# A change to a kernel

A Trainium2 kernel in raw Bass. Each change is traced through the code before it is run; then its result is given, and at the end why.

## The inputs

From the reference program:

~~~python
D_MODEL = 1024
BATCH = 1
SEQ = 512
DEPTH = 2
GRID_W = 64
CTX_LEN = 256
N_EVEN = (DEPTH + 1) // 2
N_ODD = DEPTH // 2
EPS = 1e-6
ML_HEADS = 4
ML_DK = 64
ML_DV = 128
ML_CHUNK = 64
SC_WIDTH = D_MODEL // 2
CONV_K = 3
HYB_SIZES = (ML_HEADS * ML_DK, ML_HEADS * ML_DK, ML_HEADS * ML_DV, ML_HEADS * ML_DV, 4 * ML_HEADS, SC_WIDTH, SC_WIDTH, SC_WIDTH)
HYB_IN = sum(HYB_SIZES)
HYB_OUT = ML_HEADS * ML_DV + SC_WIDTH
ATT_HEADS = 16
KV_HEADS = 4
HEAD_DIM = 64
ATT_IN = (ATT_HEADS + 2 * KV_HEADS) * HEAD_DIM
Q_BLOCK = 128
ROPE_THETA = 10000.0
MLP_HIDDEN = 4 * D_MODEL
MEM_LEN = 256
ROPE_THETA_2 = 500000.0
MLA_HEADS = 8
MLA_NOPE = 64
MLA_ROPE = 32
MLA_V = 64
MLA_Q_LORA = 384
MLA_KV_LORA = 256
DIFF_HEADS = 8
DIFF_D = 64
DIFF_ROT = DIFF_D // 4
MEM_HEADS = 4
MEM_HD = 128
N_BRANCH = 3
D_FF = 4 * D_MODEL
DEEPNORM_ALPHA = (2 * DEPTH) ** 0.25
DEEPNORM_BETA = (8 * DEPTH) ** -0.25
LN_EPS = 1e-5
MLA_OUT = MLA_HEADS * MLA_V
DIFF_QK = DIFF_HEADS * 2 * DIFF_D
def setup_inputs(seed=0):
    out = dict(first_inputs(seed))
    for name, value in second_inputs(seed + 1).items():
        if name != "x":
            out[name + "_2"] = value
    return out
def setup_inputs(seed=0):
    import zlib
    import numpy as np
    out = dict(_drawn_inputs(seed))
    spreads = {}
    factors = {'mlstm_norm_g': 5.931,
     'q_norm_g': 8.0,
     'k_norm_g': 8.0,
     'b_gate_2': 8.0,
     'mla_q_norm_2': 8.0,
     'mla_kv_norm_2': 8.0,
     'mla_w_uq_2': 3.527,
     'diff_lambda_2': 5.394,
     'diff_subln_2': 8.0}
    for name, (base, spread) in spreads.items():
        noise = np.random.default_rng([zlib.crc32(name.encode()), seed]).standard_normal(out[name].shape)
        drawn = base * np.exp(spread * noise) if base else spread * noise
        out[name] = __import__('jax').numpy.asarray(drawn.astype(out[name].dtype))
    for name, factor in factors.items():
        out[name] = (out[name] * factor).astype(out[name].dtype)
    return out
~~~

## The kernel

This version passes the check below. Parts that the changes do not touch are left out, as marked.

~~~python
from contextlib import ExitStack, contextmanager
import concourse.bass as bass
from concourse import mybir
F32, F32R, I32 = mybir.dt.float32, mybir.dt.float32r, mybir.dt.int32
ACT, ALU, AXX, AXXY = mybir.ActivationFunctionType, mybir.AluOpType, mybir.AxisListType.X, mybir.AxisListType.XY
P = 128
D, KT = 1024, 8
CTX, SEQ = 256, 512
TOK = CTX + SEQ
HALF = TOK // 2
X0 = CTX
EPS, LN_EPS = 1e-6, 1e-5
# ... lines 13 to 26 left out
    def next(self, n=1):
        self.k += n
        return self.base + self.k
# ... lines 30 to 34 left out
        self.scored, self.exps_done, self.maxima_ready, self.combined = Count(), Count(), Count(), Count()
        self.high_done, self.low_ready, self.raw_done, self.turned_ready = Count(), Count(), Count(), Count()
        self.operands_ready, self.values_ready = Count(), Count()
# ... lines 38 to 47 left out
    def __init__(self, done, entered, free=None):
        self.done, self.entered, self.free = done, entered, free
        self.at, self.count, self.uses = 0, Count(), [Count() for _ in range(4)]
# ... lines 51 to 67 left out
def repeat(eng, trips, tiles, n_tiles, counts=(), chain=None):
# ... lines 69 to 77 left out
    tiles.at = 0
    eng.sem_inc(tiles.entered, 1)
    with eng.Fori(0, trips) as i:
# ... lines 81 to 83 left out
        if chain:
            eng.wait_ge(chain[0], chain[1].base + chain[1].k)
            assert chain[1].k < chain[2], chain[1].k
            eng.sem_inc(chain[0], chain[2] - chain[1].k)
# ... lines 88 to 90 left out
    tiles.at = 0
    for (c, s), (b, k) in zip(pairs, starts):
        c.base, c.k = b, k + trips * s
def build(nc, a, out, n_blocks, extra):
    with ExitStack() as ctx:
# ... lines 96 to 99 left out
        psum = ctx.enter_context(nc.psum_tensor("psum", [P, 8, 512], F32))
        X = sb("X", [P, KT, TOK])
        Hh, Hl = sb("Hh", [P, KT, TOK], F32R), sb("Hl", [P, KT, TOK], F32R)
        Gh, Gl = sb("Gh", [P, KT, TOK], F32R), sb("Gl", [P, KT, TOK], F32R)
        raw = sb("raw", [P, 2, WORDS])
        Wh, Wl = sb("Wh", [P, 2, WORDS], F32R), sb("Wl", [P, 2, WORDS], F32R)
        M = sb("M", [P, 4096])
        hand = sb("hand", [P, 2, 512])
        Ph, Pl = sb("Ph", [P, 2, 512], F32R), sb("Pl", [P, 2, 512], F32R)
        Qh, Ql = sb("Qh", [P, 512], F32R), sb("Ql", [P, 512], F32R)
        Kh, Kl = sb("Kh", [P, TOK], F32R), sb("Kl", [P, TOK], F32R)
        Vh, Vl = sb("Vh", [P, 6, P], F32R), sb("Vl", [P, 6, P], F32R)
        diag = sb("diag", [P, 4, P])
        S0, S1 = sb("S0", [P, 512]), sb("S1", [P, 512])
# ... lines 114 to 134 left out
        bank_free = [sem(f"bank_free{b}") for b in range(4)]
# ... lines 136 to 138 left out
        for_pe, for_act = sem("for_pe"), sem("for_act")
# ... lines 140 to 146 left out
        scored, exps_done, maxima_ready, combined = sem("scored"), sem("exps_done"), sem("maxima_ready"), sem("combined")
        high_done, low_ready, raw_done, turned_ready = sem("high_done"), sem("low_ready"), sem("raw_done"), sem("turned_ready")
        operands_ready, values_ready = sem("operands_ready"), sem("values_ready")
# ... lines 150 to 193 left out
        def _(pool):
            pool.sem_inc(w_low, 2)
            with pool.Fori(0, n_blocks // 2) as i:
                for s in range(2):
                    pool.wait_ge(w_high, 2 * i + s + 1)
                    for q in range(4):
                        c = slice(q * WORDS // 4, (q + 1) * WORDS // 4)
                        last = pool.tensor_tensor(Wl[:, s, c], raw[:, s, c], Wh[:, s, c].bitcast(F32), ALU.subtract)
# ... lines 202 to 209 left out
    at = 0
# ... lines 211 to 217 left out
        lo, hi = max(t0, p0), min(t0 + n, p0 + pn)
# ... lines 219 to 227 left out
def latent_scratch(v):
    M = v["M"]
# ... lines 230 to 236 left out
def norm_scratch(v, at):
    M = v["M"]
# ... lines 239 to 251 left out
def act_program(nc, block, v, n_blocks, extra):
    X, M, hand, raw, Wh, psum, vec, lvec, sc, tab = (v[n] for n in ("X", "M", "hand", "raw", "Wh", "psum", "vec", "lvec", "sc", "tab"))
    S0, S1, D32 = v["S0"], v["S1"], v["D32"]
    handed, hand_free, a_chain, for_act = v["handed"], v["hand_free"], v["a_chain"], v["for_act"]
    @block.scalar
    def _(act):
# ... lines 258 to 309 left out
        def shifted_layer_norm(bcol, residual):
# ... lines 311 to 314 left out
            for k in range(KT):
                act.wait_ge(for_act, wants.next())
                bias = v["lvec"][:, bcol + k:bcol + k + 1]
                act.activation(v["Hh"][:, k, X0:TOK], scaled[k % 4], ACT.Identity, bias=bias).then_inc(handed, 1)
# ... lines 319 to 323 left out
        def shifted_rms(segs, layer, which, at=1024):
# ... lines 325 to 358 left out
        act.sem_inc(hand_free, 2)
# ... lines 360 to 377 left out
        for h in range(ML_HEADS):
            point = used_beside_ada(2, point)
            point = used_beside_ada(2, point)
            for group, n in ((0, CTX), (1, SEQ)):
                tiles.skip(2)
                for kt, dirs in ML_KEYS[group]:
                    act.wait_ge(for_act, wants.next())
                    for d in dirs:
                        lo, hi, dg = ml_range(group, kt, d)
                        S, j = (S0, 0) if d == "f" else (S1, 1)
                        bias = dict(bias=v["acol"][:, j, kt, h:h + 1])
# ... lines 389 to 419 left out
        diff_counts = DiffCounts()
# ... lines 421 to 436 left out
        act.sem_inc(v["exps_done"], 2)
# ... lines 438 to 443 left out
def second_act(act, v, tiles, used, used_centred, give, from_bank, loop, l, mlp, shifted_layer_norm, wants,
               next_weights, diff_counts):
    lvec, sc, psum = v["lvec"], v["sc"], v["psum"]
    def gate_from(b, i, m):
        at = LVEC["b_gate"] + i * KT + m
        from_bank(b, SEQ, ACT.Sigmoid, bias=lvec[:, at:at + 1])
    def gate(i, m):
# ... lines 451 to 475 left out
    from_bank(tiles.look(act), 4, ACT.Sqrt, scale=1.0 / 256, bias=sc[:, 60:61])
# ... lines 477 to 487 left out
    memory_act(act, v, tiles, next_weights, gate, diff_counts)
# ... lines 489 to 495 left out
def attention_views(v):
    flat = v["stage"].rearrange("p s c -> p (s c)")
    exps = [flat[:, 1536 * s:1536 * (s + 1)] for s in range(2)]
    k32, k2 = v["tab"][:, 0:TOK], v["tab"][:, TOK:2 * TOK]
    M = v["M"]
    q_raw, q_sq = ([M[:, (t + j) * SEQ:(t + j + 1) * SEQ] for j in range(2)] for t in (2, 4))
    v_raw = M[:, 6 * SEQ:6 * SEQ + TOK]
    soft = v["ada_sum"][:, 0, :]
    root_q = [[soft[:, 20 + 16 * p + 8 * t:28 + 16 * p + 8 * t] for t in range(2)] for p in range(2)]
    return exps, k32, k2, q_raw, q_sq, v_raw, soft[:, 12:14], soft[:, 14:16], soft[:, 16:18], soft[:, 52:66], root_q
def key_rows(wide, narrow, i, qt):
    q = slice(qt % 2 * P, (qt % 2 + 1) * P)
    return wide[:, 4 * i:4 * i + 4, q] if i < 2 else narrow[:].rearrange("p k (a q) -> p (k a) q", a=2)[:, :, q]
def attention_act(act, v, tiles, next_weights, counts):
    psum, vec = v["psum"], v["vec"]
# ... lines 511 to 519 stand in the diff
    def high_weights(u):
        for i in range(3):
            b = tiles.look(act)
            act.activation(key_rows(Gh, Ph, i, u % 4), psum[:, b, :].rearrange("p (k q) -> p k q", q=P),
                           ACT.Copy).then_inc(v["high_done"], 1)
    def high_output(g, t, half):
        b = tiles.look(act)
        mine, q = slice(64 * (g % 2), 64 * (g % 2) + 64), slice(X0 + 256 * half, X0 + 256 * half + 256)
        for a in range(2):
            act.activation(Gh[64 * a:64 * a + 64, 2 * g + t, q], psum[mine, b, 256 * a:256 * a + 256],
                           ACT.Copy).then_inc(v["high_done"], 1)
    def keys():
        for j in range(2):
            b = tiles.look(act)
            c = slice(j * HALF, (j + 1) * HALF)
            act.activation(k32[:, c], psum[:, b, 0:HALF], ACT.Copy)
            act.activation(k2[:, c], psum[:, b, 0:HALF], ACT.Square).then_inc(v["raw_done"], 1)
        next_weights()
    def queries(t):
        b = tiles.look(act)
        act.activation(q_raw[t], psum[:, b, :], ACT.Copy, scale=vec[:, VEC["qg"]:VEC["qg"] + 1])
# ... lines 541 to 547 left out
    def root(n):
        b = tiles.look(act)
        act.activation(roots[:, 0:n], psum[:, b, 0:n], ACT.Sqrt, scale=1.0 / 64, bias=v["sc"][:, 60:61]).then_inc(v["roots_done"], 1)
    def high_keys():
        act.activation(Kh[:], k32, ACT.Copy).then_inc(v["high_done"], 1)
    def high_queries(t):
        act.activation(Qh[:], q_raw[t], ACT.Copy).then_inc(v["high_done"], 1)
# ... lines 555 to 610 left out
def latent_act(act, v, tiles, from_bank, next_weights, gate_from, gate, counts):
    psum, X, stage, soft, S0 = (v[n] for n in ("psum", "X", "stage", "soft", "S0"))
    root_q = latent_scratch(v)[4]
    Hh, Gh, Kh, Qh, Vh = (v[n] for n in ("Hh", "Gh", "Kh", "Qh", "Vh"))
    def exps(n):
        s, j = n % 3, n % 2
        act.wait_ge(v["maxima_ready"], counts.maxima_ready.next())
# ... lines 618 to 624 left out
    def keys_and_raw_values(head):
        b = tiles.look(act)
        r = 4 + 2 * (head % 2)
        act.activation(Kh[0:64, 0:SEQ], psum[0:64, b, :], ACT.Copy).then_inc(v["high_done"], 1)
        act.activation(X[:, r:r + 2, 0:CTX], psum[:, b, :].rearrange("p (a t) -> p a t", t=CTX), ACT.Copy).then_inc(v["raw_done"], 1)
    def high_queries():
        act.wait_ge(v["turned_ready"], counts.turned_ready.next())
        act.activation(Qh[0:96, :], S0[0:96, :], ACT.Copy).then_inc(v["high_done"], 1)
# ... lines 633 to 639 left out
    def high_output(head):
        b = tiles.look(act)
        rows = slice(64 * (head % 2), 64 * (head % 2) + 64)
        act.activation(Gh[rows, head // 2, X0:TOK], psum[64:128, b, :], ACT.Copy).then_inc(v["high_done"], 1)
# ... lines 644 to 654 left out
    from_bank(tiles.look(act), 4, ACT.Sqrt, scale=1.0 / 384, bias=v["sc"][:, 60:61])
# ... lines 656 to 661 left out
        more, before = h < 7, h > 0
# ... lines 663 to 676 left out
        for qt in range(4):
# ... lines 678 to 687 left out
def diff_act(act, v, tiles, next_weights, gate_from, counts):
    psum, X, stage, soft, S0, S1 = (v[n] for n in ("psum", "X", "stage", "soft", "S0", "S1"))
    Hh, Gh, Kh, Qh, Vh = (v[n] for n in ("Hh", "Gh", "Kh", "Qh", "Vh"))
    def halves(x):
        return x.rearrange("p (a t) -> p a t", t=CTX)
    def exps(n):
        s, j = n % 3, n % 2
        act.wait_ge(v["maxima_ready"], counts.maxima_ready.next())
        for c in range(2):
            last = act.activation(stage[:, s, c * SEQ:(c + 1) * SEQ], psum[:, 4 + 2 * j + c, :], ACT.Exp,
                                  bias=soft[:, 4 * j + c:4 * j + c + 1], accum_out=soft[:, 4 * j + 2 + c:4 * j + 3 + c])
        last.then_inc(v["exps_done"], 1)
    def take_raw(c, scale=1.0):
        b = tiles.look(act)
        act.activation(X[:, 2 * c:2 * c + 2, 0:CTX], halves(psum[:, b, :]), ACT.Copy, scale=scale).then_inc(v["raw_done"], 1)
# ... lines 703 to 707 left out
    def high_turned(c):
        act.wait_ge(v["turned_ready"], counts.turned_ready.next())
        act.activation(halves((Qh[:], Kh[:, 0:SEQ])[c]), X[:, 2 * c:2 * c + 2, 0:CTX], ACT.Copy).then_inc(v["high_done"], 1)
# ... lines 711 to 714 left out
        act.activation(X[:, tile, 0:CTX], psum[:, b, 0:CTX], ACT.Copy).then_inc(v["raw_done"], 1)
        next_weights()
    def high_memory():
        act.activation(halves(Qh[:]), X[:, 0:2, 0:CTX], ACT.Copy).then_inc(v["high_done"], 1)
        act.activation(Kh[:, 0:CTX], X[:, 2, 0:CTX], ACT.Copy).then_inc(v["high_done"], 1)
    def output():
        b = tiles.look(act)
        act.activation(S0[:], psum[:, b, :], ACT.Copy)
        act.activation(S1[:], psum[:, b, :], ACT.Square).then_inc(v["output_done"], 1)
    def roots():
        b = tiles.look(act)
        act.activation(soft[:, 8:12], psum[:, b, 0:4], ACT.Sqrt, scale=1.0 / P, bias=v["sc"][:, 61:62]).then_inc(v["roots_done"], 1)
    def high_output(head):
        act.wait_ge(v["scaled"], counts.scaled.next())
        act.activation(Gh[:, head, X0:TOK], S0[:], ACT.Copy).then_inc(v["high_done"], 1)
    for h in range(8):
        more, before = h < 7, h > 0
# ... lines 732 to 774 left out
def memory_act(act, v, tiles, next_weights, gate, counts):
    psum, X, stage, soft, sc = (v[n] for n in ("psum", "X", "stage", "soft", "sc"))
    Hh, Gh, Kh, Qh, Vh = (v[n] for n in ("Hh", "Gh", "Kh", "Qh", "Vh"))
    def exps(h):
        for i in range(2):
            act.wait_ge(v["maxima_ready"], counts.maxima_ready.next())
            for a in range(2):
                c, q = 4 * (h % 2) + 2 * i + a, 2 * i + a
                last = act.activation(stage[:, h % 3, q * CTX:(q + 1) * CTX], psum[:, 4 + 2 * (h % 2) + i, a * CTX:(a + 1) * CTX], ACT.Exp,
                                      bias=soft[:, c:c + 1], accum_out=sc[:, 20 + c:21 + c])
# ... lines 785 to 787 left out
    def high_queries():
        b = tiles.look(act)
        act.activation(Qh[:], psum[:, b, :], ACT.Copy, scale=P ** -0.5).then_inc(v["high_done"], 1)
# ... lines 791 to 825 left out
def pe_program(nc, block, v, n_blocks):
    Hh, Hl, Gh, Gl, Wh, Wl = (v[n] for n in ("Hh", "Hl", "Gh", "Gl", "Wh", "Wl"))
    Ph, Pl, Qh, Ql, Kh, Kl, Vh, Vl = (v[n] for n in ("Ph", "Pl", "Qh", "Ql", "Kh", "Kl", "Vh", "Vl"))
    psum, S0, S1, M, tab, diag, onesr = (v[n] for n in ("psum", "S0", "S1", "M", "tab", "diag", "onesr"))
    ones, bones, ident, rot0, rot1, rot2 = (v[n] for n in ("ones", "bones", "ident", "rot0", "rot1", "rot2"))
    @block.tensor
    def _(pe):
        tiles = Tiles(v["tile_done"], v["loops_entered"], v["bank_free"])
        n_block, low, ready, acc = [0], Count(2), Count(), Count()
        p_slot = [0]
        def weights(width=P):
            s = n_block[0] % 2
            n_block[0] += 1
            pe.wait_ge(v["w_low"], low.next())
# ... lines 840 to 877 left out
        H, G = (Hh, Hl), (Gh, Gl)
# ... lines 879 to 882 left out
        def spread(bank, diag):
            wait_ready()
            pe.matmul(psum[:, bank, :], ones, diag, start=True, stop=True).then_inc(v["spread_done"], 1)
# ... lines 886 to 891 left out
        def layer_stats():
# ... lines 893 to 896 left out
            column_sums(b, 4, S1).then_inc(v["tile_done"], 1)
# ... lines 898 to 900 left out
        def rms_stats(segs, at=1024):
# ... lines 902 to 941 left out
        def ada_products(q):
            b = tiles.take(pe)
            for j in range(2):
# ... lines 945 to 954 left out
                for k in range(KT):
                    rows = slice(32 * (k % 4), 32 * (k % 4) + 32)
# ... lines 957 to 990 left out
        for h in range(ML_HEADS):
# ... lines 992 to 1003 left out
            for group, g0, n in ((0, 0, CTX), (1, X0, SEQ)):
# ... lines 1005 to 1009 left out
                total = sum(len(dirs) for _, dirs in steps)
                pe.wait_ge(v["acc_free"], acc.next())
                def values(kt, d, count):
# ... lines 1013 to 1017 left out
                    c, first, last = slice(lo, hi), d not in started, count
# ... lines 1019 to 1021 left out
                    pe.matmul(psum[:, 6 + j, c], onesr[:], Pl[:, s, c], start=False, stop=last).then_inc(v["acc_done"], 1)
# ... lines 1023 to 1052 left out
        diff_counts = DiffCounts()
# ... lines 1054 to 1095 left out
def attention_pe(pe, v, tiles, weights, project, project_first, mm3, exact, counts):
    psum, hand, ident, ones, bones, rot0 = (v[n] for n in ("psum", "hand", "ident", "ones", "bones", "rot0"))
    H, G, Ph, Pl = (v["Hh"], v["Hl"]), (v["Gh"], v["Gl"]), v["Ph"], v["Pl"]
    Qh, Ql, Kh, Kl, Vh, Vl = (v[n] for n in ("Qh", "Ql", "Kh", "Kl", "Vh", "Vl"))
    exp, k32, k2, q_raw, q_sq, v_raw = attention_views(v)[:6]
    keys_scaled = Count()
    def scores(g, u):
# ... lines 1103 to 1105 left out
        if u % 4 == 0:
            pe.wait_ge(v["operands_ready"], counts.operands_ready.next())
        for c in range(2):
            k = slice(c * HALF, (c + 1) * HALF)
            for i, (x, y) in enumerate(((Qh, Kh), (Qh, Kl), (Ql, Kh))):
                for a in range(2):
                    rows = slice(64 * a, 64 * a + 64)
                    mm = pe.matmul(psum[:, 4 + 2 * a + c, 0:HALF], x[rows, q], y[rows, k], start=i == 0, stop=i == 2)
                    if i == 2:
                        mm.then_inc(v["scored"], 1)
    def turned_weights(u):
        for i in range(3):
            b = tiles.take(pe)
            if i == 0:
                pe.wait_ge(v["combined"], counts.combined.next(2))
# ... lines 1121 to 1130 left out
        dst = psum[:, b, :].rearrange("p (a q) -> p a q", a=2)
# ... lines 1132 to 1145 left out
        at = 0
# ... lines 1147 to 1150 left out
        for qt in range(4):
# ... lines 1152 to 1216 left out
def latent_pe(pe, v, tiles, weights, project, mm3, exact, cq, n_block, query_sums, counts):
    psum, X, stage, S0, ident, rot1 = (v[n] for n in ("psum", "X", "stage", "S0", "ident", "rot1"))
    Hh, Hl, Qh, Ql, Kh, Kl, Vh, Vl = (v[n] for n in ("Hh", "Hl", "Qh", "Ql", "Kh", "Kl", "Vh", "Vl"))
    Ph, Pl, Wh, Wl = (v[n] for n in ("Ph", "Pl", "Wh", "Wl"))
    def scores(n):
        j = n % 2
        pe.wait_ge(v["exps_done"], counts.exps_done.next())
        for c in range(2):
            q = slice((2 * j + c) * P, (2 * j + c + 1) * P)
            mm3(psum[:, 4 + 2 * j + c, :], (Qh[0:96, q], Ql[0:96, q]), (Kh[0:96, 0:SEQ], Kl[0:96, 0:SEQ]),
                True, True).then_inc(v["scored"], 1)
# ... lines 1228 to 1247 left out
        for tt in range(4):
            mm = pe.transpose(psum[:, b, tt * P:(tt + 1) * P], X[:, 4 + 2 * (head % 2) + tt // 2, tt % 2 * P:(tt % 2 + 1) * P], ident)
        mm.then_inc(v["tile_done"], 1)
    def turned_weights(n):
        for c in range(2):
            b = tiles.take(pe)
            pe.wait_ge(v["combined"], counts.combined.next())
# ... lines 1255 to 1262 left out
        dst = psum[:, b, :].rearrange("p (a t) -> p a t", a=2)
# ... lines 1264 to 1275 left out
    for h in range(8):
        more, before = h < 7, h > 0
        pe.wait_ge(v["operands_ready"], counts.operands_ready.next())
# ... lines 1279 to 1301 left out
def diff_pe(pe, v, tiles, weights, project, mm3, exact, counts):
    psum, X, stage, S1, diag = (v[n] for n in ("psum", "X", "stage", "S1", "diag"))
    Hh, Hl, Qh, Ql, Kh, Kl, Vh, Vl = (v[n] for n in ("Hh", "Hl", "Qh", "Ql", "Kh", "Kl", "Vh", "Vl"))
    ones, ident, rot2 = v["ones"], v["ident"], v["rot2"]
    def scores(n):
        j, q = n % 2, slice(n % 4 * P, (n % 4 + 1) * P)
        pe.wait_ge(v["exps_done"], counts.exps_done.next())
        for i, (x, y) in enumerate(((Qh, Kh), (Qh, Kl), (Ql, Kh))):
            for c in range(2):
                rows = slice(64 * c, 64 * c + 64)
                mm = pe.matmul(psum[:, 4 + 2 * j + c, :], x[rows, q], y[rows, 0:SEQ], start=i == 0, stop=i == 2)
                if i == 2:
                    mm.then_inc(v["scored"], 1)
    def turned_weights(n, b=None):
        b = tiles.take(pe) if b is None else b
        pe.wait_ge(v["combined"], counts.combined.next())
# ... lines 1318 to 1326 left out
        for tt in range(4):
# ... lines 1328 to 1333 left out
        dst = psum[:, b, :].rearrange("p (a t) -> p a t", a=2)
# ... lines 1335 to 1340 left out
        for qt in range(4):
# ... lines 1342 to 1348 left out
    def values_around(n):
        (turned, turned_use), (b, use) = tiles.reserve(), tiles.reserve()
        pe.wait_ge(v["bank_free"][b], use)
        w = weights()
        for k in range(KT):
            if k == KT // 2:
                pe.wait_ge(v["bank_free"][turned], turned_use)
# ... lines 1356 to 1363 left out
        for tt in range(2):
# ... lines 1365 to 1372 left out
    for h in range(8):
        more, before = h < 7, h > 0
        pe.wait_ge(v["operands_ready"], counts.operands_ready.next())
# ... lines 1376 to 1403 left out
def memory_pe(pe, v, tiles, weights, project, mm3, counts):
    psum, X, stage, ident = (v[n] for n in ("psum", "X", "stage", "ident"))
    H, G = (v["Hh"], v["Hl"]), (v["Gh"], v["Gl"])
    Qh, Ql, Kh, Kl, Vh, Vl = (v[n] for n in ("Qh", "Ql", "Kh", "Kl", "Vh", "Vl"))
    def scores(h):
        pe.wait_ge(v["operands_ready"], counts.operands_ready.next())
        pe.wait_ge(v["exps_done"], counts.exps_done.next())
        for i in range(2):
# ... lines 1412 to 1414 left out
            mm.then_inc(v["scored"], 1)
    def turned_weights(h):
        for i in range(2):
            b = tiles.take(pe)
            pe.wait_ge(v["combined"], counts.combined.next(2))
# ... lines 1420 to 1428 left out
        dst = psum[:, b, :].rearrange("p (a t) -> p a t", a=2)
# ... lines 1430 to 1436 left out
        for tt in range(2):
# ... lines 1438 to 1456 left out
def branch(pe, tools, H, G, paired, between=None):
    tiles, weights, project, wait_ready, mm3, psum, tile_done = tools
    for m in range(0, KT, 2):
        begun = m == 0 and between
# ... lines 1461 to 1465 left out
        if begun:
# ... lines 1467 to 1469 left out
            def half(w, j):
# ... lines 1471 to 1492 left out
def dve_program(nc, block, v, a, out):
    X, M, tab, hand, psum, S0, S1 = (v[n] for n in ("X", "M", "tab", "hand", "psum", "S0", "S1"))
    Hh, Hl, Gh, Gl, Kh, Kl, Qh, Ql, Vh, Vl, Ph, Pl = (v[n] for n in ("Hh", "Hl", "Gh", "Gl", "Kh", "Kl", "Qh", "Ql", "Vh", "Vl", "Ph", "Pl"))
# ... lines 1496 to 1499 left out
    def _(dve):
# ... lines 1501 to 1504 left out
        def do(ins):
            ins.then_inc(chain_sem, 1)
            dve.wait_ge(chain_sem, chain.next())
        def tt(dst, x, y, op):
            do(dve.tensor_tensor(dst, x, y, op))
        def ts(dst, x, s0, op0, s1=None, op1=None):
            do(dve.tensor_scalar(dst, x, s0, s1, op0, op1) if op1 else dve.tensor_scalar(dst, x, s0, None, op0))
        def stt(dst, x, s, y, op0, op1):
            do(dve.scalar_tensor_tensor(out=dst, in0=x, scalar=s, in1=y, op0=op0, op1=op1))
        def cp(dst, x):
            do(dve.tensor_copy(dst, x))
        def split(hi, lo, x):
            cp(hi, x)
            tt(lo, x, hi.bitcast(F32), ALU.subtract)
        def split_to(hi, lo, x):
            ts(hi, x, 1.0, ALU.mult)
            tt(lo, x, hi.bitcast(F32), ALU.subtract)
# ... lines 1522 to 1524 left out
            slot[0] += 1
            return hand[p, s, 0:n]
        def give_back():
            dve.sem_inc(v["hand_free"], 1)
        def look():
            b = tiles.look(dve)
# ... lines 1531 to 1536 stand in the diff
            dve.sem_inc(v["for_act"], 1)
        def loop(trips, n_tiles, n_hand, n_pv=0, links=512, more=()):
            return repeat(dve, trips, tiles, n_tiles, [(took, n_hand), (pv, n_pv)] + list(more), (chain_sem, chain, links))
        def rstd_of(dst, n, p=slice(0, P)):
            do(dve.reciprocal(dst, take(n, p)))
            give_back()
        def bank_rstd(dst, n):
# ... lines 1544 to 1546 left out
        def add_squares(k, segs):
            for S, (t0, n) in zip((S0, S1), segs):
# ... lines 1549 to 1554 left out
        def rms(segs, layer, which, at=1024):
# ... lines 1556 to 1704 left out
        dve.sem_inc(v["acc_done"], 2)
        dve.sem_inc(v["acc_free"], 1)
# ... lines 1707 to 1719 left out
        def sum_ada(q):
# ... lines 1721 to 1723 left out
            dve.sem_inc(v["ada_summed"], 1)
# ... lines 1725 to 1781 left out
        for h in range(ML_HEADS):
# ... lines 1783 to 1799 left out
            for group, g0, n in ((0, 0, CTX), (1, X0, SEQ)):
# ... lines 1801 to 1833 left out
                dve.sem_inc(v["acc_free"], 1)
# ... lines 1835 to 1857 left out
            for j, (t0_, n) in enumerate(ALL_SEGS):
                b = look()
                for lo, hi, c in parts_of(t0_, n):
                    off = 1 if c == 1 else 3
                    tt(cu[:, lo + off:hi + off], psum[:, b, lo - t0_:hi - t0_], (S0, S1)[j][:, lo - t0_:hi - t0_], ALU.mult)
# ... lines 1863 to 1865 left out
            for p0, pn, c in PARTS:
# ... lines 1867 to 1869 left out
                ts(yy, cu[:, off - 1:off - 1 + pn], w[0], ALU.mult)
                stt(yy, cu[:, off:off + pn], w[1], yy, ALU.mult, ALU.add)
                stt(yy, cu[:, off + 1:off + 1 + pn], w[2], yy, ALU.mult, ALU.add)
            for t0_, n in ALL_SEGS:
# ... lines 1874 to 1877 left out
                split(Gh[:, 4 + h, t0_:t0_ + n], Gl[:, 4 + h, t0_:t0_ + n], yy)
                ada(point)
                point += 1
        for_pe()
        add_gated_squared(ALL_SEGS, 2)
        rms(ALL_SEGS, 0, 1)
        mlp(ALL_SEGS, 5)
        add_gated_squared(ALL_SEGS, 5)
# ... lines 1886 to 1892 stand in the diff
            ang, q = v["stage"][:, j, 0:SEQ], v["stage"][:, j, SEQ:2 * SEQ]
            ts(ang, M[:, 512:1024], vec[:, VEC["inv"] + j:VEC["inv"] + j + 1], ALU.mult)
            ts(q, ang, 1.0 / TWO_PI, ALU.mult)
            ts(q, q, ROUND, ALU.add)
            ts(q, q, ROUND, ALU.subtract)
        def reduced(j):
            ang, q = v["stage"][:, j, 0:SEQ], v["stage"][:, j, SEQ:2 * SEQ]
            for part in TWO_PI_PARTS:
                stt(ang, q, -part, ang, ALU.mult, ALU.add)
            ts(ang, ang, PI_BELOW, ALU.min, -PI_BELOW, ALU.max)
            for_act()
        def quarter_turned(j):
            ang = v["stage"][:, j, 0:SEQ]
            dve.wait_ge(v["sines"], 2 * j + 1)
            stt(ang, ang, -1.0, ang, ALU.mult, ALU.max)
            ts(ang, ang, -1.0, ALU.mult, TWO_PI / 4, ALU.add)
            for_act()
        def signed(j):
            sine = tab[:, (2 * j + 1) * SEQ:(2 * j + 2) * SEQ]
            ts(sine, sine, vec[:, VEC["sign"] + j:VEC["sign"] + j + 1], ALU.mult)
# ... lines 1913 to 1939 left out
        dve.sem_inc(v["layer_used"], 1)
        diff_counts.exps_done.next(2)
        with loop(2, SECOND_TILES, 192 + 2 * KT - 72 - 32 + 3 - 8, 0, links=8192, more=diff_counts.per_layer("dve") + [(spread, 7)]) as l:
            dve.wait_ge(v["layer_loaded"], 64 + 16 * l)
            kv, kv_sq, q_sq, kv_diag, root_q, root_kv = latent_scratch(v)
            cosM, sinM, cosD, sinD = (tab[:, t * SEQ:(t + 1) * SEQ] for t in range(4))
            neg_lam, gain = sc[:, 18:19], sc[:, 19:20]
# ... lines 1947 to 2002 left out
            def gate(b=None):
# ... lines 2004 to 2007 left out
            def branch(n, begun, beside=None):
                for m in range(0, KT, 2):
                    es = begun if m == 0 else None
                    if not es:
                        gates = [look(), look()]
                    for j in range(2):
# ... lines 2014 to 2018 left out
                        else:
                            tt(S0[:], psum[:, b, :], e, ALU.mult)
                            tt(dst, dst, S0[:], ALU.add)
                        give_back()
                        free(b)
                        if not es:
# ... lines 2025 to 2034 stand in the diff
            for m in range(KT):
                split(Gh[:, m, X0:TOK], Gl[:, m, X0:TOK], M[:, m * SEQ:(m + 1) * SEQ])
                for_pe()
            for m in range(KT):
                b = look()
                stt(X[:, m, X0:TOK], X[:, m, X0:TOK], ALPHA, psum[:, b, :], ALU.mult, ALU.add)
                free(b)
                centred_sums(m)
            layer_norm(LVEC["ln1_g"], LVEC["ln1_b"], True)
            mlp(X_SEGS, None)
            for m in range(KT):
                add_gated(m, X_SEGS, None)
# ... lines 2047 to 2053 stand in the diff
    cosA, sinA = M[:, 0:SEQ], M[:, SEQ:2 * SEQ]
# ... lines 2055 to 2090 stand in the diff
            dve.wait_ge(v["raw_done"], counts.raw_done.next())
            free(b)
    def inverse_roots(g, t):
        b = look()
        dve.wait_ge(v["roots_done"], counts.roots_done.next())
        free(b)
        n = 14 if t == 0 else 8
        do(dve.reciprocal(roots[:, 0:n], roots[:, 0:n]))
        ts(root_q[g % 2][t], roots[:, n - 8:n], 64 ** -0.5, ALU.mult)
        if t == 0:
            dve.tensor_tensor(diag, ident.unsqueeze(1).broadcast_to([P, 6, P]), roots[:, 0:6].unsqueeze(2).broadcast_to([P, 6, P]),
                              ALU.mult).then_inc(v["diag_ready"], 1)
    def scale_keys():
        for j in range(2):
            b = look()
            k = k32[:, j * HALF:(j + 1) * HALF]
            stt(k, k, vec[:, VEC["kg"]:VEC["kg"] + 1], psum[:, b, 0:HALF], ALU.mult, ALU.mult)
            free(b)
# ... lines 2109 to 2125 stand in the diff
            high()
            tt(Vl[:, c:c + n, :], psum[:, b, 0:n * P].rearrange("p (k d) -> p k d", d=P), Vh[:, c:c + n, :].bitcast(F32), ALU.subtract)
            free(b)
        dve.sem_inc(v["values_ready"], 1)
    raw_taken(2)
    raw_taken()
# ... lines 2132 to 2135 left out
    turn(k32[:, X0:TOK])
    turn(q_raw[0])
    dve.sem_inc(v["turned_ready"], 1)
    inverse_roots(0, 1)
    low_keys()
    low_queries(0)
    low_values()
    for g in range(4):
        more = g < 3
        for u in range(8):
# ... lines 2146 to 2160 left out
            if u == 0:
                turn(q_raw[1])
# ... lines 2163 to 2166 left out
            if more:
# ... lines 2168 to 2174 left out
                if u == 5:
                    turn(k32[:, X0:TOK])
                if u == 6:
                    turn(q_raw[0])
                    inverse_roots(g + 1, 1)
                    if g == 1:
# ... lines 2181 to 2187 stand in the diff
    sinM, cosM, sinD, cosD = tables
    def maxima(n):
        j = n % 2
        dve.wait_ge(v["scored"], counts.scored.next(2))
        largest = soft[:, 4 * j:4 * j + 2]
        do(dve.tensor_reduce(largest, psum[:, 4 + 2 * j:6 + 2 * j, :], AXX, ALU.max, negate=True))
        dve.tensor_tensor(largest, largest, root_q[:, 2 * j:2 * j + 2], ALU.mult).then_inc(v["maxima_ready"], 1)
    def divide(n):
# ... lines 2196 to 2198 left out
        do(dve.reciprocal(over, over))
        for c in range(2):
            e = stage[:, s, c * SEQ:(c + 1) * SEQ]
            dve.tensor_scalar(e, e, over[:, c:c + 1], None, ALU.mult).then_inc(v["combined"], 1)
    def high():
        dve.wait_ge(v["high_done"], counts.high_done.next())
    def raw_done():
        dve.wait_ge(v["raw_done"], counts.raw_done.next())
    def raw_queries():
        b = look()
        raw_done()
        free(b)
# ... lines 2211 to 2218 stand in the diff
    def low_keys():
# ... lines 2220 to 2231 stand in the diff
        tt(Vl[:, 0:4, :], psum[:, b, :].rearrange("p (a d) -> p a d", d=P), Vh[:, 0:4, :].bitcast(F32), ALU.subtract)
        free(b)
        dve.sem_inc(v["values_ready"], 1)
    def low_weights(qt):
# ... lines 2236 to 2249 stand in the diff
        b = look()
        tt(twin(2), psum[:, b, :].rearrange("p (a t) -> p a t", t=CTX), sinD.rearrange("p (a t) -> p a t", t=CTX), ALU.mult)
        free(b)
        tt(twin(c), twin(c), cosD.rearrange("p (a t) -> p a t", t=CTX), ALU.mult)
        tt(twin(c), twin(c), twin(2), ALU.add)
        dve.sem_inc(v["turned_ready"], 1)
    def low_twin(c):
        high()
        hi, lo = (x.rearrange("p (a t) -> p a t", t=CTX) for x in ((Qh[:], Ql[:]), (Kh[:, 0:SEQ], Kl[:, 0:SEQ]))[c])
        tt(lo, twin(c), hi.bitcast(F32), ALU.subtract)
    def twin_operands():
        low_twin(0)
        low_twin(1)
        dve.sem_inc(v["operands_ready"], 1)
    raw_queries()
    raw_queries()
    query_roots()
    rotate()
    high()
    tt(Ql[0:96, :], S0[0:96, :], Qh[0:96, :].bitcast(F32), ALU.subtract)
    low_keys()
    dve.sem_inc(v["operands_ready"], 1)
    raw_queries()
    begun = []
    for h in range(8):
        more, before = h < 7, h > 0
        maxima(2 * h)
        maxima(2 * h + 1)
        divide(2 * h)
        if more:
            raw_queries()
        divide(2 * h + 1)
        if not more:
            begun.append(gate())
        if before:
            low_output(h - 1)
        if more:
            rotate()
            low_keys()
# ... lines 2289 to 2291 left out
        for qt in range(4):
            low_weights(qt)
        dve.sem_inc(v["low_ready"], 1)
    raw_queries()
    for_pe()
    low_output(7)
    for_pe()
    begun.append(gate())
    rotate_twin(0)
# ... lines 2301 to 2307 stand in the diff
        return x.rearrange("p (a t) -> p a t", t=CTX)
    sinD, cosD = (halves(x) for x in tables)
    turned = X[:, 4:6, 0:CTX]
    diag = v["diag"][:]
    def maxima(n):
        j = n % 2
        dve.wait_ge(v["scored"], counts.scored.next(2))
        dve.tensor_reduce(soft[:, 4 * j:4 * j + 2], psum[:, 4 + 2 * j:6 + 2 * j, :], AXX, ALU.max,
                          negate=True).then_inc(v["maxima_ready"], 1)
    def combine(n):
# ... lines 2318 to 2320 left out
        do(dve.reciprocal(over, over))
        tt(over[:, 1:2], over[:, 1:2], neg_lam, ALU.mult)
        first, second = stage[:, s, 0:SEQ], stage[:, s, SEQ:2 * SEQ]
        ts(first, first, over[:, 0:1], ALU.mult)
        dve.scalar_tensor_tensor(out=first, in0=second, scalar=over[:, 1:2], in1=first, op0=ALU.mult,
                                 op1=ALU.add).then_inc(v["combined"], 1)
    def high():
        dve.wait_ge(v["high_done"], counts.high_done.next())
# ... lines 2329 to 2344 stand in the diff
        tt(raw, raw, turned, ALU.add)
        dve.sem_inc(v["turned_ready"], 1)
    def low_turned(c):
        high()
        hi, lo = ((Qh[:], Ql[:]), (Kh[:, 0:SEQ], Kl[:, 0:SEQ]))[c]
        tt(halves(lo), X[:, 2 * c:2 * c + 2, 0:CTX], halves(hi).bitcast(F32), ALU.subtract)
    def low_memory():
        high()
        tt(halves(Ql[:]), X[:, 0:2, 0:CTX], halves(Qh[:]).bitcast(F32), ALU.subtract)
        high()
        tt(Kl[:, 0:CTX], X[:, 2, 0:CTX], Kh[:, 0:CTX].bitcast(F32), ALU.subtract)
    def low_values(b, n=4):
        high()
        tt(Vl[:, 0:n, :], psum[:, b, 0:n * P].rearrange("p (a d) -> p a d", d=P), Vh[:, 0:n, :].bitcast(F32), ALU.subtract)
        free(b)
        dve.sem_inc(v["values_ready"], 1)
    def diag_of_roots(b):
# ... lines 2362 to 2364 left out
        do(dve.reciprocal(roots, roots))
        dve.tensor_tensor(diag, ident.unsqueeze(1).broadcast_to([P, 4, P]), roots.unsqueeze(2).broadcast_to([P, 4, P]),
                          ALU.mult).then_inc(v["diag_ready"], 1)
    def scale_output(b):
        stt(S0[:], S0[:], gain, psum[:, b, :], ALU.mult, ALU.mult)
        free(b)
        dve.sem_inc(v["scaled"], 1)
# ... lines 2372 to 2374 left out
    def operands_complete():
        dve.sem_inc(v["operands_ready"], 1)
    for h in range(8):
        more, before = h < 7, h > 0
# ... lines 2379 to 2418 left out
        else:
            low_memory()
            operands_complete()
            first = gate()
# ... lines 2423 to 2435 left out
def memory_dve(dve, v, look, free, do, tt, ts, stt, gate, for_pe, counts):
    psum, stage, soft, sc = (v[n] for n in ("psum", "stage", "soft", "sc"))
    Hh, Hl, Gh, Gl, Kh, Kl, Qh, Ql, Vh, Vl = (v[n] for n in ("Hh", "Hl", "Gh", "Gl", "Kh", "Kl", "Qh", "Ql", "Vh", "Vl"))
    def maxima(h):
        for i in range(2):
            c = 4 * (h % 2) + 2 * i
            dve.wait_ge(v["scored"], counts.scored.next())
            dve.tensor_reduce(soft[:, c:c + 2], psum[:, 4 + 2 * (h % 2) + i, :].rearrange("p (a k) -> p a k", k=CTX), AXX, ALU.max,
                              negate=True).then_inc(v["maxima_ready"], 1)
    def divide(h):
# ... lines 2446 to 2448 left out
        for q in range(4):
            e = stage[:, h % 3, q * CTX:(q + 1) * CTX]
            dve.tensor_scalar(e, e, over[:, q:q + 1], None, ALU.mult).then_inc(v["combined"], 1)
    def low(dst, src, hi):
        dve.wait_ge(v["high_done"], counts.high_done.next())
        tt(dst, src, hi.bitcast(F32), ALU.subtract)
    def low_queries():
# ... lines 2456 to 2459 left out
        dve.sem_inc(v["operands_ready"], 1)
    def low_keys():
        b = look()
        low(Kl[:, 0:CTX], psum[:, b, 0:CTX], Kh[:, 0:CTX])
        free(b)
# ... lines 2465 to 2468 left out
    def low_values():
# ... lines 2470 to 2472 left out
        dve.sem_inc(v["values_ready"], 1)
    def low_weights(h, i):
        b = look()
        at = slice(4 * (h % 2) + i, 4 * (h % 2) + 4, 2)
# ... lines 2477 to 2482 left out
    begun = []
    for h in range(4):
# ... lines 2485 to 2495 left out
        dve.sem_inc(v["low_ready"], 1)
# ... lines 2497 to 2508 left out
def weight_blocks(w):
    import numpy as np
    def block(m, cols, rows=slice(None), width=P):
# ... lines 2512 to 2549 left out
    for l in range(2):
# ... lines 2551 to 2571 left out
        first = branch(0, slice(0, 512), True)
# ... lines 2573 to 2670 left out
~~~

## The check

Each version is built for the chip and then run in the instruction-level simulator with its race detector on. The run must end, and the outputs must be finite and agree with the reference within bounds. A version can fail by a data race, a semaphore race, a deadlock, NaN or inf, wrong values, a read of memory that it has not written, or a refusal by the build. The simulator fills memory that was never written with NaN and refuses most reads of bytes that still belong to an earlier tile.

## Change 1, to the kernel above

~~~diff
--- before.py
+++ after.py
@@ -511,9 +511,9 @@
     Gh, Ph, Kh, Qh, Vh = (v[n] for n in ("Gh", "Ph", "Kh", "Qh", "Vh"))
     exp, k32, k2, q_raw, q_sq, v_raw, neg, bias, total, roots, root_q = attention_views(v)
     def exps(g, u):
-        act.wait_ge(v["maxima_ready"], counts.maxima_ready.next())
         t, qt = u // 4, u % 4
         for a in range(2):
+            act.wait_ge(v["maxima_ready"], counts.maxima_ready.next())
             e = exp[u % 2][:, TOK * a:TOK * (a + 1)].rearrange("p (c k) -> p c k", c=2)
             act.activation(e, psum[:, 4 + 2 * a:6 + 2 * a, 0:HALF], ACT.Exp, scale=root_q[g % 2][t][:, 2 * qt + a:2 * qt + a + 1],
                            bias=bias[:, a:a + 1], accum_out=total[:, a:a + 1]).then_inc(v["exps_done"], 1)
@@ -1531,6 +1531,8 @@
             return b
         def free(b):
             dve.sem_inc(v["bank_free"][b], 1)
+        def tt_last(b, dst, x, y, op):
+            dve.tensor_tensor(dst, x, y, op).then_inc(v["bank_free"][b], 1)
         def for_pe():
             dve.sem_inc(v["for_pe"], 1)
         def for_act():
@@ -1886,7 +1888,7 @@
         rms(ALL_SEGS, 1, 0)
         dve.wait_ge(v["layer_loaded"], 16)
         diff_counts = DiffCounts()
-        attention_dve(dve, v, look, free, do, tt, ts, stt, diff_counts)
+        attention_dve(dve, v, look, free, do, tt, tt_last, ts, stt, diff_counts)
         for_pe()
         for_act()
         def angles(j):
@@ -2025,10 +2027,10 @@
                             free(gates[j])
                     if beside and m == 0:
                         beside()
-            begun, twin_operands = latent_dve(dve, v, look, free, do, tt, ts, (sinM, cosM, sinD, cosD), root_q,
+            begun, twin_operands = latent_dve(dve, v, look, free, do, tt, tt_last, ts, (sinM, cosM, sinD, cosD), root_q,
                                               lambda: inverse_roots(root_q), gate, for_pe, diff_counts)
             branch(0, begun, twin_operands)
-            begun = diff_dve(dve, v, look, free, do, tt, ts, stt, (sinD, cosD), neg_lam, gain, gate, for_pe, diff_counts)
+            begun = diff_dve(dve, v, look, free, do, tt, tt_last, ts, stt, (sinD, cosD), neg_lam, gain, gate, for_pe, diff_counts)
             branch(1, begun)
             begun = memory_dve(dve, v, look, free, do, tt, ts, stt, gate, for_pe, diff_counts)
             branch(2, begun)
@@ -2047,7 +2049,7 @@
                 centred_sums(m)
             layer_norm(LVEC["ln2_g"], LVEC["ln2_b"], False)
             dve.sem_inc(v["layer_used"], 1)
-def attention_dve(dve, v, look, free, do, tt, ts, stt, counts):
+def attention_dve(dve, v, look, free, do, tt, tt_last, ts, stt, counts):
     psum, vec, S0, ident, M = (v[n] for n in ("psum", "vec", "S0", "ident", "M"))
     Gh, Gl, Ph, Pl, Kh, Kl, Qh, Ql, Vh, Vl = (v[n] for n in ("Gh", "Gl", "Ph", "Pl", "Kh", "Kl", "Qh", "Ql", "Vh", "Vl"))
     exp, k32, k2, q_raw, q_sq, v_raw, neg, bias, total, roots, root_q = attention_views(v)
@@ -2055,36 +2057,42 @@
     diag = v["hand"][:].rearrange("p s c -> p (s c)")[:, 0:TOK].rearrange("p (b q) -> p b q", q=P)
     def maxima(g, u):
         t, qt = u // 4, u % 4
-        dve.wait_ge(v["scored"], counts.scored.next(4))
         for a in range(2):
+            dve.wait_ge(v["scored"], counts.scored.next(3 if a == 0 else 1))
             do(dve.tensor_reduce(neg[:, a:a + 1], psum[:, 4 + 2 * a:6 + 2 * a, 0:HALF], AXXY, ALU.max, negate=True))
-        tt(bias, neg, root_q[g % 2][t][:, 2 * qt:2 * qt + 2], ALU.mult)
-        dve.sem_inc(v["maxima_ready"], 1)
+            dve.tensor_tensor(bias[:, a:a + 1], neg[:, a:a + 1], root_q[g % 2][t][:, 2 * qt + a:2 * qt + a + 1],
+                              ALU.mult).then_inc(v["maxima_ready"], 1)
     def combine(u):
         dve.wait_ge(v["exps_done"], counts.exps_done.next(2))
         do(dve.reciprocal(total, total))
         for a in range(2):
             e = exp[u % 2][:, TOK * a:TOK * (a + 1)]
-            ts(e, e, total[:, a:a + 1], ALU.mult)
-            dve.sem_inc(v["combined"], 1)
+            dve.tensor_scalar(e, e, total[:, a:a + 1], None, ALU.mult).then_inc(v["combined"], 1)
     def high(n=1):
         dve.wait_ge(v["high_done"], counts.high_done.next(n))
     def low_weights(u):
         for i in range(3):
             b = look()
             high()
-            tt(key_rows(Gl, Pl, i, u % 4), psum[:, b, :].rearrange("p (k q) -> p k q", q=P),
-               key_rows(Gh, Ph, i, u % 4).bitcast(F32), ALU.subtract)
-            free(b)
+            low, bank = key_rows(Gl, Pl, i, u % 4), psum[:, b, :].rearrange("p (k q) -> p k q", q=P)
+            if i < 2:
+                tt_last(b, low, bank, key_rows(Gh, Ph, i, u % 4).bitcast(F32), ALU.subtract)
+            else:
+                tt(low, bank, key_rows(Gh, Ph, i, u % 4).bitcast(F32), ALU.subtract)
+        free(b)
         dve.sem_inc(v["low_ready"], 1)
     def low_output(g, t, half):
         b = look()
         mine, q = slice(64 * (g % 2), 64 * (g % 2) + 64), slice(X0 + 256 * half, X0 + 256 * half + 256)
         high(2)
-        for a in range(2):
-            rows = slice(64 * a, 64 * a + 64)
-            tt(Gl[rows, 2 * g + t, q], psum[mine, b, 256 * a:256 * a + 256], Gh[rows, 2 * g + t, q].bitcast(F32), ALU.subtract)
-        free(b)
+        rows = slice(0, 64), slice(64, P)
+        dve.tensor_tensor(Gl[rows[0], 2 * g + t, q], psum[mine, b, 0:256], Gh[rows[0], 2 * g + t, q].bitcast(F32), ALU.subtract)
+        low, bank, hi = Gl[rows[1], 2 * g + t, q], psum[mine, b, 256:512], Gh[rows[1], 2 * g + t, q].bitcast(F32)
+        if (g, t, half) == (3, 1, 1):
+            tt(low, bank, hi, ALU.subtract)
+            free(b)
+        else:
+            tt_last(b, low, bank, hi, ALU.subtract)
     def raw_taken(n=1):
         for _ in range(n):
             b = look()
@@ -2109,17 +2117,15 @@
         dve.sem_inc(v["keys_scaled"], 1)
     def turn(x):
         b = look()
-        tt(S0[:], psum[:, b, :], sinA, ALU.mult)
-        free(b)
+        tt_last(b, S0[:], psum[:, b, :], sinA, ALU.mult)
         tt(x, x, cosA, ALU.mult)
         tt(x, x, S0[:], ALU.add)
     def low_keys():
         high()
-        tt(Kl[:], k32, Kh[:].bitcast(F32), ALU.subtract)
+        dve.tensor_tensor(Kl[:], k32, Kh[:].bitcast(F32), ALU.subtract)
     def low_queries(t):
         high()
-        tt(Ql[:], q_raw[t], Qh[:].bitcast(F32), ALU.subtract)
-        dve.sem_inc(v["operands_ready"], 1)
+        dve.tensor_tensor(Ql[:], q_raw[t], Qh[:].bitcast(F32), ALU.subtract).then_inc(v["operands_ready"], 1)
     def low_values():
         for c, n in ((0, 4), (4, 2)):
             b = look()
@@ -2181,7 +2187,7 @@
                         raw_taken(2)
     low_weights(7)
     low_output(3, 1, 1)
-def latent_dve(dve, v, look, free, do, tt, ts, tables, root_q, query_roots, gate, for_pe, counts):
+def latent_dve(dve, v, look, free, do, tt, tt_last, ts, tables, root_q, query_roots, gate, for_pe, counts):
     psum, stage, soft, S0, S1 = (v[n] for n in ("psum", "stage", "soft", "S0", "S1"))
     Hh, Hl, Gh, Gl, Kh, Kl, Qh, Ql, Vh, Vl = (v[n] for n in ("Hh", "Hl", "Gh", "Gl", "Kh", "Kl", "Qh", "Ql", "Vh", "Vl"))
     X = v["X"]
@@ -2211,8 +2217,7 @@
     def rotate():
         b = look()
         r = slice(64, 96)
-        tt(S1[r, :], psum[r, b, :], sinM[r, :], ALU.mult)
-        free(b)
+        tt_last(b, S1[r, :], psum[r, b, :], sinM[r, :], ALU.mult)
         tt(S0[r, :], S0[r, :], cosM[r, :], ALU.mult)
         tt(S0[r, :], S0[r, :], S1[r, :], ALU.add)
         dve.sem_inc(v["turned_ready"], 1)
@@ -2220,12 +2225,10 @@
         b = look()
         high()
         raw_done()
-        tt(Kl[0:64, 0:SEQ], psum[0:64, b, :], Kh[0:64, 0:SEQ].bitcast(F32), ALU.subtract)
-        free(b)
+        tt_last(b, Kl[0:64, 0:SEQ], psum[0:64, b, :], Kh[0:64, 0:SEQ].bitcast(F32), ALU.subtract)
     def low_queries():
         high()
-        tt(Ql[0:96, :], S0[0:96, :], Qh[0:96, :].bitcast(F32), ALU.subtract)
-        dve.sem_inc(v["operands_ready"], 1)
+        dve.tensor_tensor(Ql[0:96, :], S0[0:96, :], Qh[0:96, :].bitcast(F32), ALU.subtract).then_inc(v["operands_ready"], 1)
     def low_values():
         b = look()
         high()
@@ -2236,14 +2239,20 @@
         b = look()
         high()
         at = (slice(None), slice(qt // 2, KT, 2), slice(qt % 2 * P, (qt % 2 + 1) * P))
-        tt(Hl[at], psum[:, b, :].rearrange("p (a q) -> p a q", q=P), Hh[at].bitcast(F32), ALU.subtract)
-        free(b)
+        if qt < 3:
+            tt_last(b, Hl[at], psum[:, b, :].rearrange("p (a q) -> p a q", q=P), Hh[at].bitcast(F32), ALU.subtract)
+        else:
+            tt(Hl[at], psum[:, b, :].rearrange("p (a q) -> p a q", q=P), Hh[at].bitcast(F32), ALU.subtract)
+            free(b)
     def low_output(head):
         b = look()
         high()
         rows = slice(64 * (head % 2), 64 * (head % 2) + 64)
-        tt(Gl[rows, head // 2, X0:TOK], psum[64:128, b, :], Gh[rows, head // 2, X0:TOK].bitcast(F32), ALU.subtract)
-        free(b)
+        if head < 7:
+            tt_last(b, Gl[rows, head // 2, X0:TOK], psum[64:128, b, :], Gh[rows, head // 2, X0:TOK].bitcast(F32), ALU.subtract)
+        else:
+            tt(Gl[rows, head // 2, X0:TOK], psum[64:128, b, :], Gh[rows, head // 2, X0:TOK].bitcast(F32), ALU.subtract)
+            free(b)
     def twin(c):
         return X[:, 2 * c:2 * c + 2, 0:CTX]
     def rotate_twin(c):
@@ -2301,7 +2310,7 @@
     rotate_twin(1)
     low_values()
     return begun, twin_operands
-def diff_dve(dve, v, look, free, do, tt, ts, stt, tables, neg_lam, gain, gate, for_pe, counts):
+def diff_dve(dve, v, look, free, do, tt, tt_last, ts, stt, tables, neg_lam, gain, gate, for_pe, counts):
     psum, X, stage, soft, S0, ident = (v[n] for n in ("psum", "X", "stage", "soft", "S0", "ident"))
     Hh, Hl, Gh, Gl, Kh, Kl, Qh, Ql, Vh, Vl = (v[n] for n in ("Hh", "Hl", "Gh", "Gl", "Kh", "Kl", "Qh", "Ql", "Vh", "Vl"))
     def halves(x):
@@ -2329,16 +2338,17 @@
     def low_weights(qt, b):
         high()
         at = (slice(None), slice(qt // 2, KT, 2), slice(qt % 2 * P, (qt % 2 + 1) * P))
-        tt(Hl[at], psum[:, b, :].rearrange("p (a q) -> p a q", q=P), Hh[at].bitcast(F32), ALU.subtract)
-        free(b)
-        if qt == 3:
+        if qt < 3:
+            tt_last(b, Hl[at], psum[:, b, :].rearrange("p (a q) -> p a q", q=P), Hh[at].bitcast(F32), ALU.subtract)
+        else:
+            tt(Hl[at], psum[:, b, :].rearrange("p (a q) -> p a q", q=P), Hh[at].bitcast(F32), ALU.subtract)
+            free(b)
             dve.sem_inc(v["low_ready"], 1)
     def raw_taken(b):
         dve.wait_ge(v["raw_done"], counts.raw_done.next())
         free(b)
     def turned_part(b):
-        tt(turned, halves(psum[:, b, :]), sinD, ALU.mult)
-        free(b)
+        tt_last(b, turned, halves(psum[:, b, :]), sinD, ALU.mult)
     def rotate(c):
         raw = X[:, 2 * c:2 * c + 2, 0:CTX]
         tt(raw, raw, cosD, ALU.mult)
~~~

### Trace

1. Hunks in diff order.
- `exps` (attention, ACT): the `maxima_ready` wait moves into the `a` loop.
- New helper `tt_last`: the tensor_tensor increments `bank_free[b]` itself, with no `chain_sem` increment and no wait.
- Three signatures and calls gain `tt_last`.
- `maxima` (attention): the `scored` wait splits 3+1, and `bias[:, a]` is produced per `a`, each incrementing `maxima_ready`.
- `combine`: each scaling increments `combined` on completion.
- Attention `low_weights`, `low_output`, `turn`, `low_keys`, `low_queries`: chained waits are dropped except on the last pieces.
- Latent `rotate`, `low_keys`, `low_queries`, `low_weights`, `low_output`: the same kind of edit.
- Diff `low_weights`, `turned_part`: the same.

2. `scored` split. `scores` loops c, then i, then a, incrementing at `i == 2`. The four increments are (c0,a0), (c0,a1), (c1,a0), (c1,a1), into banks 4, 6, 5, 7. After 3, banks 4 and 5 are complete, which is exactly what the a=0 reduce reads through `psum[:, 4:6, 0:HALF]`. Bank 7 may still be written by PE, but it is another bank. The fourth increment releases a=1 on banks 6 and 7. The Trainium skill states that matmuls complete in program order, so value 3 can only mean those three.

3. `maxima_ready`. Per u, DVE increments twice and ACT takes two `next()` calls: the first u uses 1 and 2, a middle u=16 uses 33 and 34, the last of 32 uses 63 and 64. Later users continue from the same Count, and the layer loop rebases from k. `neg[:, a]` is chained through `do` before the multiply reads it, and the multiply signals on its own completion. ACT a=0 reads `bias[:, 0:1]` and banks 4 and 5 while DVE reduces banks 6 and 7, so the banks are disjoint. The slices `2*qt+a` match the former pair. The PE wait guarding reuse of banks 4 to 7 stands in left-out lines 1103 to 1105, and the increments of `exps_done` are unchanged.

4. `combine`. `total` is chained after its reciprocal. Each scaling has its own `e` half and increments `combined` on completion. PE takes `next(2)` at i=0, so both halves have landed. The next ACT write of `total` follows a later `maxima_ready`, now attached to a DVE instruction. VectorE is a strict FIFO, so that completion follows the scaling's reads, provided the left-out loop calls combine before the next maxima.

5. `turn`. `tt_last` writes S0, then `tt(x, x, cosA)` is issued and waited for, then the add reads S0. Is S0 stale? One intervening waited DVE instruction lies between, and the skill names either a semaphore or one intervening op as removing the stale read. The same holds for latent `rotate` with S1 between partitions 64 and 96, and for `turned_part` at the printed tail of `rotate_twin`-like code, where a chained multiply or add follows.

6. Attention `low_weights`. For i=0 and 1 the bank is released by the instruction. For i=2 the subtract is waited for, then `free(b)` runs once outside the loop with b from i=2. There are three releases for three banks. `low_ready` follows the waited subtract, so the earlier two are complete too.

7. Attention `low_output`. The first half signals nothing and the second releases the bank, covering both through FIFO order. Case (3,1,1) stays waited, and `for_pe()` comes after it. Operand shapes and start partitions are unchanged, and only one input is PSUM.

8. Attention `low_keys` then `low_queries(0)`. Kl is written unsignalled, then Ql is written with `operands_ready` on its completion. FIFO completion covers Kl. Only the first call pair is printed; calls inside the g loop are left out.

9. Latent `low_weights`: qt=3 is waited for before `low_ready`. Latent `low_output`: head 7 is waited for before `for_pe()`. Diff `low_weights` signals `low_ready` only after the waited qt=3. Each of these keeps a wait before a plain `sem_inc`.

10. Latent `low_keys`. Now `tt_last(b, Kl[0:64, 0:SEQ], ...)` ends it, signalling only `bank_free[b]`. Who tells PE that Kl is written? Inside the head loop `low_keys()` is followed by left-out lines 2289 to 2291, where `low_queries`, now signalling on its Ql write, would cover it. Before the loop the printed code is different:
`tt(Ql[0:96, :], S0[0:96, :], ...)`
`low_keys()`
`dve.sem_inc(v["operands_ready"], 1)`.
The Ql write is waited for, but the Kl subtract is issued after it and is not. The `sem_inc` is a sequencer instruction. The skill says that such an increment waits only for dispatch of the earlier engine instructions, not for their completion.

11. The consumer for h=0: PE runs `pe.wait_ge(v["operands_ready"], ...)`, then `scores(0)` through `mm3` with `(Kh[0:96, 0:SEQ], Kl[0:96, 0:SEQ])`. It reads Kl partitions 0 to 63, columns 0 to 511, which the subtract may still be writing. Its other wait, `exps_done`, is pre-credited with 2 and says nothing of DVE. Could `bank_free[b]` order them? That bank is one of four in rotation, and PE needs it only when it takes that bank again. DVE consumes just one further bank, in `raw_queries()`, before `maxima(0)`, which waits on these very scores. So four more takes before `scores(0)` would not fit the DVE order; the exact PE lines 1279 to 1301 are left out. No later chained DVE instruction stands before the increment either.

12. Remaining: `bank_free[b]` increments now come partly from engine completion and partly from the sequencer. PE waits for each use before the bank can be filled and released again, so they stay ordered. Counts of releases are unchanged, and no deadlock appears.

13. Weighing: counts, banks and shapes agree. The fault is the pre-loop `low_keys()` in `latent_dve`, whose Kl write is no longer ordered before the sequencer increment of `operands_ready` that lets PE read Kl. It recurs in each of the two layer trips. The race detector should report the Kl write against the PE read before any value comparison. The remaining doubt is the left-out PE lines and how the detector orders a sequencer increment. The forecast is a data race.

Verdict before the run: it fails with a data race (chance of passing: 10 in 100).

### Result

The version failed with a data race.

~~~text
RaceCondition: Single-core race (core 0)
READ(Kl) without proper synchronization with prior op WRITE(Kl) which is DVE instruction #1788, but this READ is only synchronized with DVE instructions through #1787.
Prior Instruction I-24575 : DVE TensorTensor wait:S[raw_done]>=R[DVE_tmp_24572] out=[dt.float32r@Kl_set:[[768, 64], [1, 512]]] in=[dt.float32@psum_set+512:[[4096, 64], [1, 512]], dt.float32@Kh_set:[[768, 64], [1, 512]]] op=AluOpType.subtract  update:S[bank_free1]++1
Current Instruction I-9058 :  PE Matmult out=[dt.float32@psum_set+2048:[[4096, 128], [1, 512]]] in=[dt.float32r@Kl_set:[[768, 96], [1, 512]], dt.float32r@Qh_set:[[512, 96], [1, 128]]] start_tensor_calc=False stop_tensor_calc=False tile_size=(128, 128) tile_position=(0, 0) 
~~~

## Trying a fix

Steps 10 and 11 found this. DVE instruction #1788, I-24575, is the pre-loop `low_keys()` write of `Kl`, signalling only `bank_free1`; matmul I-9058 is its reader, ordered only through #1787. That one call needs a waited subtract before `operands_ready`; `low_keys` itself can stay.

~~~diff
--- before.py
+++ after.py
@@ -2277,5 +2277,9 @@
     high()
     tt(Ql[0:96, :], S0[0:96, :], Qh[0:96, :].bitcast(F32), ALU.subtract)
-    low_keys()
+    b = look()
+    high()
+    raw_done()
+    tt(Kl[0:64, 0:SEQ], psum[0:64, b, :], Kh[0:64, 0:SEQ].bitcast(F32), ALU.subtract)
+    free(b)
     dve.sem_inc(v["operands_ready"], 1)
     raw_queries()
~~~

The pre-loop `Kl` subtract is now waited for on `chain_sem`, so `operands_ready` covers it. The bank, `high_done` and `raw_done` counts keep their order; the chain gains one link, as before the change, which should fit its limit of 8192. The in-loop `low_keys()` likely precedes `low_queries()` in left-out lines. A later race that the first one hid, there or in the differential part, is the main risk. Chance of passing: 86 in 100.

The patched version passed the check.

The run confirms that waiting for the pre-loop `Kl` subtract cures the fault: the race is gone and no later one shows; the patched version was not run on a chip. `operands_ready` now follows that write, as it did before the change. What is given up is one unwaited subtract per layer trip; `low_keys` keeps `tt_last` inside the head loop. That `low_queries()` follows there was, as the forecast said, likely only: those lines are left out.

## Why change 1 failed

The deciding rule comes from the skill's PSUM page: a sequencer-only increment waits for earlier instructions to be dispatched, not completed. Before the change `low_keys()` ended in the chained `tt`, whose wait on `chain_sem` held DVE until the subtract had completed, so the plain `sem_inc` behind the call could stand for that write. By the same rule a chip running the failing version could let PE read stale Kl (not run).

The trace in hindsight. The forecast of a data race was right. Step 10 decided it, by following the pre-loop call to its plain increment, and step 11 named the PE read that the message reports. Step 1 is too broad where it says that chained waits stay "on the last pieces": attention `low_queries` keeps none, and `low_output` keeps one only for (3,1,1), as steps 7 and 8 have it. Step 5 misplaces one use: "at the printed tail of `rotate_twin`-like code". `turned_part` belongs to `diff_dve`, whose `rotate(c)` starts with `tt(raw, raw, cosD, ALU.mult)` and later adds `turned`; the call of `turned_part` is left out, so that order was a guess. Step 11 also rules out four more takes before `scores(0)` by the DVE order, which does not follow: PE could fill three further banks unread, and the fourth take would wait only for the release by `low_keys()` itself. It is the message that shows no such order. Steps 3 (the PE wait that guards banks 4 to 7), 4, 8, 10 (calls inside the head loop) and 11 (PE lines around the scores) also leaned on left-out lines. The result settles step 13's doubt about how the detector treats the plain increment. The other shortened waits stand in the patched version, whose pass clears them in the simulator only.

To carry over. When a helper loses its completion wait and signals only one semaphore, check every call site for a plain `sem_inc` behind it that publishes the same write to another engine; a call before the loop may lack the completion-attached signal that covers the calls inside it.
